# A change to a kernel

A Trainium2 kernel in raw Bass. Each change is traced through the code before it is run; then its result is given, and at the end why.

## The inputs

From the reference program:

~~~python
D_MODEL = 1024
BATCH = 1
SEQ = 256
DEPTH = 2
GRID_W = 64
CTX_LEN = 256
HEAD_DIM = 64
MIX_WIDTH = 1024
N_MOD = 9
FFN_HIDDEN = 2816
NORM_EPS = 1e-6
FOURIER_GROUPS = 4
FOURIER_WIDTH = FOURIER_GROUPS * HEAD_DIM
GLA_HEADS = 6
GLA_DK = 64
GLA_DV = 128
GLA_GATE_RANK = 16
GLA_TAU = 16.0
GLA_CHUNK = 64
CONV_GROUPS = 4
CONV_WIDTH = CONV_GROUPS * HEAD_DIM
CONV_TAPS = 3
DIFF_HEADS = 6
DIFF_DV = 2 * HEAD_DIM
Q_BLOCK = 128
ROPE_THETA = 10000.0
ROPE_AXIS_DIM = HEAD_DIM // 2
N_EVEN = (DEPTH + 1) // 2
N_ODD = DEPTH // 2
EVEN_SPLITS = (FOURIER_WIDTH, GLA_HEADS * GLA_DK, GLA_HEADS * GLA_DK, GLA_HEADS * GLA_DV, GLA_HEADS * GLA_DV, GLA_GATE_RANK, GLA_GATE_RANK)
EVEN_IN = sum(EVEN_SPLITS)
ODD_SPLITS = (CONV_WIDTH, CONV_WIDTH, CONV_WIDTH, DIFF_HEADS * 2 * HEAD_DIM, DIFF_HEADS * 2 * HEAD_DIM, DIFF_HEADS * DIFF_DV)
ODD_IN = sum(ODD_SPLITS)
N_MIXERS = 2
RET_QK_DIM = 256
RET_HEADS = D_MODEL // RET_QK_DIM
RET_V_DIM = 2 * RET_QK_DIM
RET_CHUNK = 128
def setup_inputs(seed=0):
    out = dict(first_inputs(seed))
    for name, value in second_inputs(seed + 1).items():
        if name != "x":
            out[name + "_2"] = value
    return out
def setup_inputs(seed=0):
    import zlib
    import numpy as np
    out = dict(_drawn_inputs(seed))
    spreads = {}
    factors = {'ada_b': 2.928,
     'norm_ffn1': 4.454,
     'norm_ffn2': 4.954,
     'gla_gate_b': 6.765,
     'gla_norm': 5.666,
     'conv_b': 187.438,
     'lambda_q1': 8.0,
     'lambda_k1': 8.0,
     'lambda_q2': 3.47,
     'diff_norm': 25.463,
     'rel_bias_2': 5.267}
    for name, (base, spread) in spreads.items():
        noise = np.random.default_rng([zlib.crc32(name.encode()), seed]).standard_normal(out[name].shape)
        drawn = base * np.exp(spread * noise) if base else spread * noise
        out[name] = jnp.asarray(drawn.astype(out[name].dtype))
    for name, factor in factors.items():
        out[name] = (out[name] * factor).astype(out[name].dtype)
    return out
~~~

## The kernel

This version passes the check below. Parts that the changes do not touch are left out, as marked.

~~~python
import math
from contextlib import ExitStack
import numpy as np
import concourse.bass as bass
from concourse import mybir
P = 128
F32 = mybir.dt.float32
F32R = mybir.dt.float32r
ALU = mybir.AluOpType
ACT = mybir.ActivationFunctionType
AX = mybir.AxisListType.X
D = 1024
KC = D // P
T = 256
TB = T // P
# ... lines 16 to 19 left out
EPS_LN = 1e-5
MODS = 9
GLA_HEADS, GLA_DK, GLA_DV, GLA_CHUNK, GLA_TAU = 6, 64, 128, 64, 16.0
# ... lines 23 to 26 left out
ATT_HEADS, ATT_GROUPS = 16, 3
# ... lines 28 to 47 left out
        self.name, self.sem, self.step, self.value, self.at = name, sem, step, 0, {}
# ... lines 49 to 51 left out
    def then_inc(self, signal, *events):
        signal.value += signal.step
        for event in events:
            assert self.ins is None or signal.at[event] == signal.value, (signal.name, event)
            assert self.ins is not None or event not in signal.at, (signal.name, event)
            signal.at[event] = signal.value
        if self.ins is not None:
            self.ins.then_inc(signal.sem, signal.step)
class Engine:
# ... lines 61 to 65 left out
    def wait_ge(self, signal, event):
        if self.eng is None:
            return
        n = signal.at[event]
        if n > self.waited.get(signal.name, 0):
            self.eng.wait_ge(signal.sem, n)
            self.waited[signal.name] = n
    def matmul(self, out, lhsT, rhs, start, stop, loose=False):
        return Issued(self.eng and self.eng.matmul(out, lhsT, rhs, start=start, stop=stop, skip_group_check=loose))
    def transpose(self, out, in_):
        return Issued(self.eng and self.eng.transpose(out, in_, self.k.ident[:, :]))
    def activation(self, out, in_, func, scale=1.0, bias=0.0, accum=None):
        if accum is None:
            return Issued(self.eng and self.eng.activation(out, in_, func, bias=bias, scale=scale))
        return Issued(self.eng and self.eng.activation(out, in_, func, bias=bias, scale=scale, accum_out=accum))
    def tensor_tensor(self, out, a, b, op):
        return Issued(self.eng and self.eng.tensor_tensor(out, a, b, op))
    def tensor_scalar(self, out, a, s1, op0, s2=None, op1=None):
        if s2 is None:
            return Issued(self.eng and self.eng.tensor_scalar(out, a, s1, None, op0))
        return Issued(self.eng and self.eng.tensor_scalar(out, a, s1, s2, op0, op1))
    def scalar_tensor_tensor(self, out, a, s, b, op0, op1):
        return Issued(self.eng and self.eng.scalar_tensor_tensor(out, a, s, b, op0, op1))
    def running_sum(self, out, keep, a):
        return Issued(self.eng and self.eng.tensor_tensor_scan(out, keep, a, 0.0, ALU.mult, ALU.add))
    def reciprocal(self, out, a):
        return Issued(self.eng and self.eng.reciprocal(out, a))
# ... lines 93 to 100 left out
    def bank(self, name, signal, event, hold=False, of=None):
        if of is not None:
            b = of[self.turns.get(of, 0) % len(of)]
            self.turns[of] = self.turns.get(of, 0) + 1
        else:
            while self.turn in self.holds:
                self.turn = (self.turn + 1) % 8
            b = self.turn
            self.turn = (b + 1) % 8
        if hold:
            self.holds.add(b)
        if b in self.used:
            self.wait_ge(*self.used[b])
        self.used[b] = (signal, event)
        self.k.bank_at[name] = b
        return self.k.psum[b]
# ... lines 117 to 120 left out
        self.tag, self.hi, self.lo = tag, hi, lo
class Unit:
    pass
class Kernel:
    def small(self, name, a=0, b=None):
        s, e = SMALL_AT[name]
        return self.small_t[:, s + a:(e if b is None else s + b)]
    def mod(self, layer, part):
        at = (layer * MODS + part) * KC
        return self.mod_t[:, at:at + KC, :]
    def place(self, name, at, shape, dtype=F32):
# ... lines 132 to 135 left out
    def out_of(self, name):
        return self.psum[self.bank_at[name]]
# ... lines 138 to 141 left out
def take(e, name, w, k0, kn, c0, cn, split=True, book=False, summed=False):
# ... lines 143 to 146 left out
        u.name, u.index, u.kn, u.cn, u.split, u.summed = name, len(k.stream), kn, cn, split, summed
# ... lines 148 to 204 left out
def project(e, u, c, x, n, bank, ks=range(KC), k0=0, start=True, stop=True):
    for kk in ks:
# ... lines 207 to 221 left out
    for kk in order[1:]:
        if kk in aside:
# ... lines 224 to 233 left out
    for kk in range(KC):
# ... lines 235 to 240 left out
        bank = e.bank(names[q], *taken[q])
# ... lines 242 to 247 left out
SUM_HALVES = [(part, h) for f in ("a0", "b0", "a1") for part in SUM_PARTS[f] for h in range(2)]
# ... lines 249 to 252 left out
    at = FOLDED.index(part)
# ... lines 254 to 262 left out
    layer, at = divmod(part, MODS)
    u = take(e, ("ada", part, c), k.io["ada_w"][layer], 0, KC, at * D + c * 256, 256, split=False)
    e.wait_ge(k.scalar, "cs")
    bank = e.bank(("ada", part), k.scalar, ("ada", part), hold=True) if c == 0 else k.out_of(("ada", part))
    for kk in range(KC):
        g = kk % 4
        mm = e.matmul(bank[32 * g:32 * g + 32, 0:256], k.cs[:, kk, 6 - 2 * c:38 - 2 * c], u.raw[:, kk, :], c == 0 and kk < 4,
                      c == 3 and kk >= 4, loose=True)
# ... lines 271 to 285 left out
    bank = e.bank(("fold", part), k.vector, ("mod", part))
# ... lines 287 to 289 left out
        mm = e.matmul(bank[:, 8 * j:8 * j + 8], k.ada_rows[:, rows_buffer(part), j * P:(j + 1) * P], k.fold[:, :], True, True)
# ... lines 291 to 320 left out
def dve_mod(e, part):
    k = e.k
    at = part * KC
    e.wait_ge(k.product, ("fold", part))
    e.wait_ge(k.load("small"), "small")
    bias = k.small("ada_b", at, at + KC).rearrange("p (c j o) -> p j c o", j=2, o=1).broadcast_to([P, 2, 4, 2])
    e.tensor_tensor(k.mod_t[:, at:at + KC, :].rearrange("p (c j) r -> p j c r", j=2),
                    k.out_of(("fold", part))[:, 0:16].rearrange("p (j c r) -> p j c r", j=2, c=4), bias,
                    ALU.add).then_inc(k.vector, ("mod", part))
# ... lines 330 to 342 left out
    layer, at = divmod(part, MODS)
    return take(e, ("sum", part, h, kh), e.k.io["ada_w"][layer], 4 * kh, 4, at * D + h * 512, 512, split=False,
                book=True, summed=True)
def pe_sums(e, f):
# ... lines 347 to 350 left out
    for part, h in sums_done(f, b, 1):
        acc = k.sums[SUM_HALVES.index((part, h)) % 2]
        bank = e.bank(("ada", part), k.scalar, ("ada", part), hold=True) if h == 0 else k.out_of(("ada", part))
        e.wait_ge(k.vector, ("sum", part, h, 1))
        e.wait_ge(k.pooled, "one")
        for i in range(4 * h, 4 * h + 4):
            g, at = i % 4, i // 2 % 2 * 256
            mm = e.matmul(bank[32 * g:32 * g + 32, 0:256], k.sel[:, 7 - i:39 - i], acc[:, i % 2, at:at + 256], h == 0, h == 1,
                          loose=True)
# ... lines 360 to 369 left out
def dve_sums(e, f):
# ... lines 371 to 374 left out
    for n in sum_units(f, b):
        part, h, kh = SUM_PARTS[f][n // 4], n // 2 % 2, n % 2
        u, turn = sum_unit(e, f, n), SUM_HALVES.index((part, h))
        acc = k.sums[turn % 2]
# ... lines 379 to 383 left out
        for kk in range(4):
# ... lines 385 to 418 left out
def act_square(e, nid, kk, n, done):
    k = e.k
    if done is not None:
        e.wait_ge(k.vector, done)
    if kk == 0:
        if nid:
            e.wait_ge(k.product, ("stat", nid - 1))
        e.activation(k.acc[:, 0:n], k.hT[:, 0, 0:n], ACT.Square).then_inc(k.scalar, ("square", nid, 0))
        return
    if kk >= 3:
        e.wait_ge(k.pooled, ("sum", nid, kk - 2))
    e.activation(k.sq[:, kk % 2, 0:n], k.hT[:, kk, 0:n], ACT.Square).then_inc(k.scalar, ("square", nid, kk))
def pool_square_sum(e, nid, n):
    k = e.k
    for kk in range(1, KC - 1):
        e.wait_ge(k.scalar, ("square", nid, kk))
        if kk > 1:
            e.wait_ge(k.pooled, ("sum", nid, kk - 1))
        e.tensor_tensor(k.acc[:, 0:n], k.acc[:, 0:n], k.sq[:, kk % 2, 0:n], ALU.add).then_inc(k.pooled, ("sum", nid, kk))
def pe_rows(e, ncol, outs):
    k = e.k
    for c in range(ncol):
        e.wait_ge(k.vector, ("diag", e.diags))
        e.matmul(outs[c], k.ones[:, :], k.diag[:, e.diags % 4, :], True, True).then_inc(k.product, ("row", e.diags))
        e.diags += 1
def act_std(e, name, ncol, width, eps, stat, done):
    k = e.k
# ... lines 446 to 455 stand in the diff
            e.wait_ge(k.product, ("row", e.diags - 4))
        e.tensor_scalar(k.diag[:, e.diags % 4, :], k.ident[:, :], k.rs2[:, c:c + 1], ALU.mult).then_inc(
            k.vector, ("diag", e.diags))
        e.diags += 1
def pe_keep_busy(e, n):
    k = e.k
    bank = e.bank("spare", None, None)
    del e.used[k.bank_at["spare"]]
    for _ in range(n):
        e.matmul(bank[:, 0:P], k.ident[:, :], k.ones[:, :], True, True)
def pe_rms_rows(e, nid, n, taken):
    k = e.k
    stat = e.bank(("stat", nid), k.scalar, ("std", nid))
    if nid in NORM_STEPS:
        pe_ada_one(e)
    else:
        pe_keep_busy(e, 5)
    e.wait_ge(k.pooled, ("sum", nid, KC - 2))
    for tb in range(n // P):
        e.matmul(stat[:, tb:tb + 1], k.acc[:, tb * P:(tb + 1) * P], k.ones[:, 0:1], tb == 0, False, loose=True)
    e.wait_ge(k.scalar, ("square", nid, KC - 1))
    for tb in range(n // P):
        mm = e.matmul(stat[:, tb:tb + 1], k.sq[:, (KC - 1) % 2, tb * P:(tb + 1) * P], k.ones[:, 0:1], False, True, loose=True)
    mm.then_inc(k.product, ("stat", nid))
# ... lines 480 to 483 left out
    rows = e.bank(("rows", nid), *taken, hold=True)
# ... lines 485 to 487 left out
        take(e, name, w, 0, KC, c0, 256, book=True)
# ... lines 489 to 496 left out
def act_prenorm(e, nid, n, layer, part, first):
# ... lines 498 to 501 left out
    for kk in range(KC):
        for c in range(n // T):
            cs = slice(c * T, (c + 1) * T)
            e.wait_ge(k.vector, ("scaled", nid, kk, c))
# ... lines 506 to 513 left out
def dve_prenorm(e, nid, n, layer, part, gain, first):
# ... lines 515 to 521 left out
    e.scalar_tensor_tensor(k.coef[:, :, :], k.mod(layer, part + 1), 1.0, g, ALU.add, ALU.mult).then_inc(
        k.vector, ("coef", nid))
    e.wait_ge(k.vector, ("coef", nid))
    e.wait_ge(k.product, ("row", e.diags - 1))
    rows = k.out_of(("rows", nid))
    def scaled(kk):
        if kk >= 2:
            e.wait_ge(k.scalar, (("x", nid), "hi", kk - 2))
            e.wait_ge(k.vector, (("x", nid), "lo", kk - 2))
        for c in range(n // T):
            cs = slice(c * T, (c + 1) * T)
            done = [("scaled", nid, kk, c)] + [("scaled", nid, kk)] * (c == n // T - 1)
            e.scalar_tensor_tensor(k.tmp[:, kk % 2, cs], k.hT[:, kk, cs], k.coef[:, kk, c:c + 1], rows[:, cs],
                                   ALU.mult, ALU.mult).then_inc(k.vector, *done)
    scaled(0)
    for kk in range(KC):
# ... lines 538 to 555 left out
def dve_gated(e, stage, half, kk, name, done, n):
    k = e.k
    bank = k.out_of(name)
    e.wait_ge(k.product, done)
    e.wait_ge(k.vector, ("gate", stage))
    for c in range(n // T):
        cs = slice(c * T, (c + 1) * T)
        ins = e.scalar_tensor_tensor(k.hT[:, kk, cs], bank[:, cs], k.gate[:, kk, c:c + 1], k.hT[:, kk, cs],
                                     ALU.mult, ALU.add)
    ins.then_inc(k.vector, ("h", stage, half, kk))
NORMED_BY = {"c0": 0, "att_out": 1, "c1": 2}
def dve_residual(e, stage, half, kk, name, done, first):
    k = e.k
    bank = k.out_of(name)
    e.wait_ge(k.product, done)
    if half == first:
        if stage in NORMED_BY:
            e.wait_ge(k.pooled, ("normed", NORMED_BY[stage], kk))
        ins = e.scalar_tensor_tensor(k.hT[:, kk, 0:T], k.hT[:, kk, 0:T], ALPHA, bank[:, 0:T], ALU.mult, ALU.add)
    else:
        e.wait_ge(k.vector, ("h", stage, half - 1, kk))
        ins = e.tensor_tensor(k.hT[:, kk, 0:T], k.hT[:, kk, 0:T], bank[:, 0:T], ALU.add)
    ins.then_inc(k.vector, ("h", stage, half, kk))
def pool_sum(e, stage, which):
    k = e.k
    for kk in range(KC - 1):
        e.wait_ge(k.vector, ("h", stage, 1, kk))
        if kk:
# ... lines 584 to 589 stand in the diff
    return Operand(tag, k.place("hid_hi", MID, [P, 12, 2 * T], F32R), k.place("hid_lo", MID + 24576, [P, 12, 2 * T], F32R))
def in_name(f, j, base, q):
    return (f, "in", j, base, q)
def out_name(f, half, m):
    return (f, "out", half, m)
def pe_ffn(e, f, w_in, w_out, x, n, between, gate):
    k, e.ada_owed = e.k, True
    for half, (j0, jn) in enumerate(HALVES):
# ... lines 598 to 623 left out
def act_ffn(e, f, n, between, gate, after):
    k, e.ada_owed = e.k, True
    def silu(j, q):
        e.wait_ge(k.product, in_name(f, j, 0, q))
        if j:
            e.wait_ge(k.vector, (f, "gated", j - 2, q))
        e.activation(k.sg[:, q, 0:n], k.out_of(in_name(f, j, 0, q))[:, 0:n], ACT.Silu).then_inc(k.scalar, (f, "silu", j, q))
    def hid_hi(half, j0, j, q):
        hid = hidden(k, (f, half))
        e.wait_ge(k.vector, (f, "gated", j, q))
        if half:
            e.wait_ge(k.product, (out_name(f, 0, KC - 1), 1))
        e.activation(hid.hi[:, j - j0 + q, 0:n], k.tmp[:, q, 0:n], ACT.Copy).then_inc(k.scalar, (hid.tag, "hi", j - j0 + q))
    for half, (j0, jn) in enumerate(HALVES):
        for j in range(j0, j0 + jn, 2):
            act_split(e, (f, "in", j, 0))
            if j == 0:
                for q in range(2):
                    silu(j, q)
                    hid_hi(half, j0, j, q)
            else:
                silu(j, 0)
                silu(j, 1)
                act_split(e, (f, "in", j, 1))
                hid_hi(half, j0, j, 0)
                hid_hi(half, j0, j, 1)
            between(e)
        if half == 0:
            gate(e)
        for c in range(KC // 2):
            act_split(e, (f, "out", half, c, 0))
            act_split(e, (f, "out", half, c, 1))
            after(e, half, 2 * c)
            after(e, half, 2 * c + 1)
            between(e)
def dve_ffn(e, f, n, ahead, between, gate, update):
    k, e.ada_owed = e.k, True
    def gated(half, j0, j, q):
# ... lines 662 to 664 left out
        if j == 0 and f in NORMED_BY:
            e.wait_ge(k.pooled, ("normed", NORMED_BY[f], KC - 1))
# ... lines 667 to 669 left out
        e.tensor_tensor(k.tmp[:, q, 0:n], k.out_of(in_name(f, j, 1, q))[:, 0:n], k.sg[:, q, 0:n], ALU.mult).then_inc(
            k.vector, (f, "gated", j, q))
        e.wait_ge(k.scalar, (hid.tag, "hi", j - j0 + q))
        e.tensor_tensor(hid.lo[:, j - j0 + q, 0:n], k.tmp[:, q, 0:n], hid.hi[:, j - j0 + q, 0:n].bitcast(F32),
                        ALU.subtract).then_inc(k.vector, (hid.tag, "lo", j - j0 + q))
    for half, (j0, jn) in enumerate(HALVES):
# ... lines 676 to 701 left out
def over_tiles(e, s, cols, split, out, between):
    split(e, (s, cols[0]))
# ... lines 704 to 706 left out
    for a, c in enumerate(cols[2:], 2):
        split(e, (s, c))
# ... lines 709 to 715 left out
def act_mix_out(e, s, between, after):
    e.ada_owed = True
    over_tiles(e, s, MIX_COLS, act_split, lambda i, name: after(e, 1, i), between)
# ... lines 719 to 721 left out
def pe_deep_out(e, s, w, x, n):
    k = e.k
    for c in range(KC // 2):
        names = [(s, 256 * c, q) for q in range(2)]
        banks = [e.bank(names[q], k.vector, ("h", s, 1, 2 * c + q)) for q in range(2)]
        for k0 in (0, KC):
            u = take(e, (s, c, k0), w, k0, KC, c * 256, 256)
            for q in range(2):
# ... lines 730 to 739 stand in the diff
        dve_split(e, (s, c, KC))
        for q in range(2):
            update(e, 1, 2 * c + q, (s, 256 * c, q), ((s, 256 * c, q), KC))
# ... lines 743 to 779 stand in the diff
        if split:
            e.activation(k.x2.hi[:, kk, 0:T], k.tmp[:, kk % 2, 0:T], ACT.Identity, bias=bias).then_inc(
                k.scalar, (("ln", which), "hi", kk))
        else:
            e.activation(k.hT[:, kk, 0:T], k.tmp[:, kk % 2, 0:T], ACT.Identity, bias=bias).then_inc(
# ... lines 785 to 813 stand in the diff
        e.wait_ge(k.vector, ("scaled", "ln", which, kk))
        e.tensor_scalar(k.hT[:, kk, 0:T], k.tmp[:, kk % 2, 0:T], k.small("ln_bias", which * KC + kk, which * KC + kk + 1),
                        ALU.add).then_inc(k.pooled, ("normed", which, kk))
def by_chunk(ap):
    return ap.rearrange("p (c i) -> p c i", i=GLA_CHUNK)
# ... lines 819 to 850 left out
        at = 64 * (par ^ hl)
# ... lines 852 to 856 left out
def sp_even_early(e):
    k = e.k
    t = Even(k)
    e.wait_ge(k.pooled, "gw_zeros")
# ... lines 861 to 877 left out
    bank = e.bank("even_g", k.scalar, "zg")
# ... lines 879 to 882 left out
        for tb in range(4):
# ... lines 884 to 907 left out
        bank = e.bank(("gates", m, d), k.vector, ("biased", m, d))
        e.matmul(bank[:, :], t.gw[96:128, d, m * P:(m + 1) * P], t.zg[96:128, :], True, True).then_inc(
            k.product, ("gates", m, d))
def pe_fourier(e, t, c):
    k = e.k
    bank = e.bank(("four_d", c), k.scalar, ("four_y", c))
    for s in range(2):
        along = e.bank(("four_t", 2 * c + s), k.scalar, ("four_a", 2 * c + s))
        e.wait_ge(k.load("four_t"), "four_t")
        e.wait_ge(k.vector, ("rows", 0, 3))
        for tb in range(2):
# ... lines 919 to 926 left out
def pe_pair_inside(e, t, m):
    k = e.k
    for d in range(2):
        bank = e.bank(("keys", m, d), k.scalar, ("ksn", m, d))
        e.wait_ge(k.vector, ("ks", m, d))
        for tb in range(4):
            mm = e.transpose(bank[:, tb * P:(tb + 1) * P], t.ks[:, m, d, tb * P:(tb + 1) * P])
        mm.then_inc(k.product, ("keys", m, d))
    for d in range(2):
        e.wait_ge(k.pooled, ("kd", m, d))
        e.wait_ge(k.vector, ("qd", m, d))
        banks = [e.bank(("inside", m, d, hl), k.vector, ("min", m, d, hl)) for hl in range(2)]
        for tb in range(4):
# ... lines 940 to 945 left out
    e.wait_ge(k.vector, ("rows", 1536, 3))
# ... lines 947 to 956 left out
def pe_pair_outputs(e, t, m):
    k = e.k
    banks = [e.bank(("gla", 2 * m + hl), k.vector, ("normed", "gla", 2 * m + hl), of=EVEN_HEADS) for hl in range(2)]
    for d in range(2):
        e.wait_ge(k.pooled, ("kept", m, d))
        for tb in range(4):
# ... lines 963 to 980 left out
def pe_pair_turn(e, t, m):
    k = e.k
    for hd in (2 * m, 2 * m + 1):
        bank = e.bank(("gla_turn", hd), k.vector, ("gla_y", hd), of=EVEN_HEADS)
        e.wait_ge(k.vector, ("normed", "gla", hd))
        for tb in range(4):
# ... lines 987 to 996 left out
def act_even(e):
# ... lines 998 to 1014 left out
    for c in range(3):
# ... lines 1016 to 1018 left out
        for j in range(2):
# ... lines 1020 to 1022 left out
            e.wait_ge(k.pooled, ("kd", m, 1))
# ... lines 1024 to 1046 left out
        e.activation(l, l, ACT.Ln, bias=k.one[:, 0:1]).then_inc(k.scalar, ("gate_ln", m, d))
# ... lines 1048 to 1078 left out
def act_spreads(e, t, m):
    k = e.k
    for hd in (2 * m, 2 * m + 1):
        e.wait_ge(k.product, ("gla", hd))
        e.wait_ge(k.scalar, ("gla_square", hd - 1, 3) if hd else "root_table")
        for tb in range(4):
# ... lines 1085 to 1088 left out
        e.activation(k.rs[:, 4 * hd:4 * hd + 4], k.rs[:, 4 * hd:4 * hd + 4], ACT.Sqrt, scale=1.0 / GLA_DV,
                     bias=k.eps[:, 0:1]).then_inc(k.scalar, ("gla_std", hd))
# ... lines 1091 to 1102 left out
        at = c0 - 1024
        for tb in range(4):
# ... lines 1105 to 1175 left out
def dve_inside(e, t, m):
# ... lines 1177 to 1180 left out
    for d in range(2):
        a = t.att[m][:, d, :].rearrange("p (a b) -> p a b", b=GLA_CHUNK)
        low = t.lim[:, 2 * d, :, :].broadcast_to([P, 4, GLA_CHUNK])
# ... lines 1184 to 1254 left out
    bank = e.bank(("rope", tag, i), k.vector, ("rope_sin", tag, i))
# ... lines 1256 to 1287 left out
        self.sq = k.place("df_sq", MID + 48192, [P, P])
# ... lines 1289 to 1325 left out
        bank = e.bank((s, col, j), k.scalar, ("raw", "odd", i))
# ... lines 1327 to 1332 left out
        c, tb = divmod(b, 4)
# ... lines 1334 to 1336 left out
        bank = e.bank(("odd_v", c, tb), k.vector, ("odd_v", c, tb), of=ODD_V)
# ... lines 1338 to 1377 left out
    bank = e.bank(("diff_turn", i), k.scalar, ("aT", i), of=ODD_TURN)
    e.wait_ge(k.vector, ("diff_a", i))
    for kb in range(4):
        mm = e.transpose(bank[:, kb * P:(kb + 1) * P], t.e[:, i % t.NS, 0, kb * P:(kb + 1) * P])
# ... lines 1382 to 1385 left out
    g, at = divmod(i, 4)
    bank = e.bank(("diff_o", g), k.vector, ("diff_normed", 4 * g + 3), of=ODD_SUM) if at == 0 else k.out_of(("diff_o", g))
# ... lines 1388 to 1390 left out
        mm = e.matmul(bank[:, at * P:(at + 1) * P], t.aT[:, i % t.NS, kb, :], t.v[:, kb, hd * P:(hd + 1) * P], kb == 0, kb == 3)
# ... lines 1392 to 1394 left out
    bank = e.bank(("diff_f", g), k.vector, (("mix", 1), "lo", 3 + 2 * g), of=ODD_SCORES)
    for i in range(4 * g, 4 * g + 4):
        e.wait_ge(k.vector, ("diff_normed", i))
        mm = e.transpose(bank[:, (i % 4) * P:(i % 4 + 1) * P], t.o[:, i, :])
    mm.then_inc(k.product, ("diff_f", g))
def act_odd(e):
# ... lines 1401 to 1413 left out
        bank = k.out_of((*name, j))
# ... lines 1415 to 1422 left out
    def exp(i):
        for s in range(2):
# ... lines 1425 to 1427 left out
            e.activation(t.e[:, i % t.NS, s, :], k.out_of(("diff", i, s))[:, :], ACT.Exp, scale=HD ** -0.5,
                         bias=t.sc[:, i, 2 + s:3 + s], accum=t.sc[:, i, 4 + s:5 + s]).then_inc(k.scalar, ("diff_exp", i, s))
# ... lines 1430 to 1435 left out
    def squares(g):
        e.wait_ge(k.product, ("diff_o", 4 * g + 3))
        for i in range(4 * g, 4 * g + 4):
            if i:
                e.wait_ge(k.scalar, ("diff_sq", i - 1))
            e.activation(t.sq[:, :], k.out_of(("diff_o", g))[:, (i % 4) * P:(i % 4 + 1) * P], ACT.Square,
                         accum=t.norm[:, 0, i:i + 1]).then_inc(k.scalar, ("diff_sq", i))
    def root(g):
        e.wait_ge(k.vector, ("diff_spread", g))
        e.activation(t.norm[:, 1, 4 * g:4 * g + 4], t.norm[:, 0, 4 * g:4 * g + 4], ACT.Sqrt, scale=1.0 / (2 * HD),
                     bias=k.eps[:, 0:1]).then_inc(k.scalar, ("diff_std", g))
# ... lines 1447 to 1481 left out
def dve_odd(e):
# ... lines 1483 to 1501 left out
    def spread(g):
# ... lines 1503 to 1508 left out
    def normed(g):
# ... lines 1510 to 1518 left out
    def low(g):
        e.wait_ge(k.scalar, (("mix", 1), "hi", 3 + 2 * g))
        e.scalar_tensor_tensor(t.out.lo[:, 2 + 2 * g:4 + 2 * g, :],
                               k.out_of(("diff_f", g))[:, :].rearrange("p (a b) -> p a b", a=2), k.lam[:, 6:7],
                               t.out.hi[:, 2 + 2 * g:4 + 2 * g, :].bitcast(F32), ALU.mult, ALU.subtract).then_inc(
                                   k.vector, *[(("mix", 1), "lo", 2 + 2 * g + h) for h in range(2)])
    e.tensor_scalar(k.lam[:, 6:7], k.small("diff_norm"), 1.0 - LAM_INIT, ALU.mult).then_inc(k.vector, "diff_gain")
    for b in range(12):
        c, tb = divmod(b, 4)
# ... lines 1528 to 1602 left out
class Retention:
# ... lines 1604 to 1614 left out
        self.S = k.place("rt_S", XN + 16384, [P, RET_HEADS, 384])
        self.y = k.place("rt_y", XN + 22528, [P, 2, TB, RET_DV])
        self.sq = k.place("rt_sq", XN + 30720, [P, RET_DV])
        self.out = Operand("ret", k.place("rt_hi", MID, [P, 16, T], F32R), k.place("rt_lo", MID + 32768, [P, 16, T], F32R))
        self.dst = [(self.q if m < 8 else self.k)[:, m % 8, :] for m in range(16)]
    def sums(self, hd, tb=None):
        return self.sc[:, hd, 0, :] if tb is None else self.sc[:, hd, 0, tb:tb + 1]
    def neg_mean(self, hd, tb=None):
        return self.sc[:, hd, 1, :] if tb is None else self.sc[:, hd, 1, tb:tb + 1]
    def spread(self, hd, tb=None):
        return self.sc[:, hd, 2, :] if tb is None else self.sc[:, hd, 2, tb:tb + 1]
    def rstd(self, hd, tb=None):
# ... lines 1627 to 1653 left out
        for tb in range(TB):
# ... lines 1655 to 1671 left out
    bank = e.bank(("ret_s", hd), k.vector, ("ret_S", hd))
    e.wait_ge(k.vector, ("turned", "ret", 15))
    for jb, (i0, i1, at) in enumerate(((0, T, 0), (P, T, T))):
# ... lines 1675 to 1683 left out
    bank = e.bank(("ret_o", hd, 0), k.scalar, ("ret_y", hd, 0))
    e.matmul(bank[:, :], t.S[:, hd, 0:P], t.v[:, 0, vs], True, True).then_inc(k.product, ("ret_o", hd, 0))
    bank = e.bank(("ret_o", hd, 1), k.scalar, ("ret_y", hd, 1))
# ... lines 1687 to 1691 left out
        bank = e.bank(("ret_t", hd, i), k.vector, ("ret_gated", hd, i))
# ... lines 1693 to 1708 left out
        for tb in range(TB):
# ... lines 1710 to 1716 left out
        for tb in range(TB):
# ... lines 1718 to 1722 left out
        e.activation(t.rstd(hd), t.spread(hd), ACT.Sqrt, scale=1.0 / RET_DV, bias=k.eps[:, 1:2]).then_inc(
            k.scalar, ("ret_std", hd))
# ... lines 1725 to 1766 left out
        for tb in range(TB):
# ... lines 1768 to 1793 left out
        for tb in range(TB):
# ... lines 1795 to 1816 left out
class Dilated:
# ... lines 1818 to 1832 left out
        self.bias = [[k.hT[:, 3 * h:3 * h + 3, T:2 * T] for h in range(2)], [bias1[:, h, :, :] for h in range(2)]]
# ... lines 1834 to 1837 left out
        at = (2 if r == 0 else 0) + h
        return self.sc[:, p, at:at + 1]
    def den(self, p, r, h=None):
        at = 6 if r == 0 else 4
        return self.sc[:, p, at:at + 2] if h is None else self.sc[:, p, at + h:at + h + 1]
    def inv(self, p, r, h=None):
        at = 10 if r == 0 else 8
        return self.sc[:, p, at:at + 2] if h is None else self.sc[:, p, at + h:at + h + 1]
    def rows(self, p, r, h):
# ... lines 1847 to 1852 left out
    at = 3 * (s // 2) + 2 * (s % 2)
# ... lines 1854 to 1898 left out
        bank = e.bank(("att_v", j, g), k.vector, ("att_v", j, g), of=ATT_SUM)
        for tb in range(TB):
# ... lines 1901 to 1928 left out
    pe_tiles(e, "att_out", k.io["attn_w_out"], MIX_COLS, t.out, T, taken, lambda e: None,
             {5: last_but_one, 6: lambda e: pe_att_values(e, t, t.PAIRS - 1)})
# ... lines 1931 to 1952 left out
    bank = e.bank(("att_t", p, r), k.scalar, ("pT", p, r), of=ATT_TURN)
# ... lines 1954 to 1962 left out
        bank = e.bank(("att_t", p, 3 + h), k.scalar, ("pT", p, 3 + h), of=ATT_TURN)
# ... lines 1964 to 1969 left out
    bank = e.bank(("att_o", p), k.scalar, ("att_taken", p), of=ATT_SUM)
# ... lines 1971 to 1998 left out
        bank = k.out_of(("att_t", p, r))
# ... lines 2000 to 2099 left out
def dve_att_sums0(e, t, p):
    k = e.k
    for h in range(2):
# ... lines 2103 to 2105 left out
        e.scalar_tensor_tensor(t.rows(p, 0, h), k.out_of(("att_s", p, h, 2))[:, 0:3 * P].rearrange("p (g c) -> p g c", g=3),
                               HD ** -0.5, t.bias[p][h][:, :, ::-1][:, :, P:T], ALU.mult, ALU.add).then_inc(
                                   k.vector, ("att_sum", p, h, 2))
    for h in range(2):
        e.wait_ge(k.vector, ("att_sum", p, h, 2))
        e.minus_max(t.neg_max(p, 0, h), t.rows(p, 0, h).rearrange("p g c -> p (g c)")).then_inc(k.vector, ("att_max", p, 0, h))
def pool_dilated(e):
    k = e.k
    t = Dilated(k)
    for p in range(t.PAIRS):
        for r in (1, 0):
            for h in range(2):
                E = t.rows(p, r, h)
                e.wait_ge(k.vector, ("att_inv", p, r))
                e.tensor_scalar(E, E, t.inv(p, r, h), ALU.mult).then_inc(k.pooled, ("att_p", p, r, h))
# ... lines 2121 to 2124 left out
def pe_start(e, x):
# ... lines 2126 to 2132 left out
    stat = e.bank(("stat", 0), k.scalar, ("std", 0))
# ... lines 2134 to 2136 left out
    mm.then_inc(k.product, ("stat", 0))
    rows = e.bank(("rows", 0), k.vector, ("scaled", 0, KC - 1), hold=True)
# ... lines 2139 to 2188 left out
def act_start(e):
    k, n = e.k, 2 * T
    for kk in range(KC):
        e.wait_ge(k.load(f"hT{kk // 2}"), "hT")
# ... lines 2193 to 2195 left out
        e.activation(out, k.hT[:, kk, 0:n], ACT.Square).then_inc(k.scalar, ("square", 0, kk))
# ... lines 2197 to 2199 left out
    for c in range(4):
# ... lines 2201 to 2205 left out
        for kk in range(2 * c, 2 * c + 2):
            e.wait_ge(k.vector, ("scaled", 0, kk))
# ... lines 2208 to 2211 left out
def dve_start(e):
    k, n = e.k, 2 * T
    for kk in range(1, KC):
        e.wait_ge(k.scalar, ("square", 0, kk))
        if kk > 1:
            e.wait_ge(k.vector, ("first_sum", kk - 1))
        e.tensor_tensor(k.acc[:, 0:n], k.acc[:, 0:n], k.sq[:, kk % 2, 0:n], ALU.add).then_inc(k.vector, ("first_sum", kk))
# ... lines 2219 to 2221 left out
    rows = k.out_of(("rows", 0))
    def low(kk):
        e.wait_ge(k.scalar, (("x", 0), "hi", kk))
        for r in range(2):
            cs = slice(r * T, (r + 1) * T)
            ins = e.scalar_tensor_tensor(k.x.lo[:, kk, cs], k.tmp[:, kk % 2, cs], k.mod(0, 0)[:, kk, r:r + 1],
                                         k.x.hi[:, kk, cs].bitcast(F32), ALU.add, ALU.subtract)
        ins.then_inc(k.vector, (("x", 0), "lo", kk))
    for c in range(4):
# ... lines 2231 to 2233 left out
        for part in (1, 0):
            bias = k.small("ada_b", part * KC + 2 * c, part * KC + 2 * c + 2).rearrange("p (k o) -> p k o", o=1)
            e.tensor_tensor(k.mod(0, part)[:, chunks, :], sums[:, :, 1 - part, :], bias.broadcast_to([P, 2, 2]), ALU.add).then_inc(
# ... lines 2237 to 2239 left out
        e.scalar_tensor_tensor(k.coef[:, chunks, :], k.mod(0, 1)[:, chunks, :], 1.0, gain, ALU.add, ALU.mult).then_inc(
            k.vector, ("first_coef", c))
        e.wait_ge(k.vector, ("first_coef", c))
        if c == 0:
            e.wait_ge(k.product, ("row", e.diags - 1))
        for kk in range(2 * c, 2 * c + 2):
# ... lines 2246 to 2252 left out
            ins.then_inc(k.vector, ("scaled", 0, kk))
            low(kk)
def pe_program(e):
    k, io = e.k, e.k.io
    e.wait_ge(k.load("ident"), "ident")
    e.wait_ge(k.load("small"), "small")
    e.wait_ge(k.pooled, "one")
# ... lines 2260 to 2279 left out
    for l in range(2):
# ... lines 2281 to 2284 left out
        pe_ffn(e, f"c{l}", io["ffn_w_up"][l], io["ffn_w_down"][l], Operand(("ln", 2 * l), k.x2.hi, k.x2.lo), T,
               lambda e: None, lambda e: None)
        pe_layer_norm(e, 2 * l + 1)
def act_program(e):
    k = e.k
    e.wait_ge(k.load("small"), "small")
    e.wait_ge(k.pooled, "cs_zeros")
    e.activation(k.cs[:, :, 6:8], k.small("cond").rearrange("p (k c) -> p k c", c=2), ACT.Silu).then_inc(k.scalar, "cs")
    for l, n2 in ((0, 2 * T), (1, T)):
        nid = 3 * l
        def after(stage, nid, n, last):
            def squares(e, half, kk):
                if half == last:
                    act_square(e, nid, kk, n, ("h", stage, half, kk))
            return squares
# ... lines 2300 to 2303 left out
        act_ffn(e, f"a{l}", 2 * T, lambda e: act_between(e, f"a{l}"), lambda e: None, after(f"a{l}", nid + 1, 2 * T, 1))
        act_prenorm(e, nid + 1, 2 * T, l, 3, ("odd", 768) if l else ("even", 256))
        (act_odd if l else act_even)(e)
        act_mix_out(e, ("mix", l), act_ada_step, after(("mix", l), nid + 2, n2, 1))
        act_prenorm(e, nid + 2, n2, l, 6, (f"b{l}", "in", 0, 0))
        act_ffn(e, f"b{l}", n2, lambda e: act_between(e, f"b{l}"), lambda e: None, after(f"b{l}", nid + 3, n2, 1))
    act_std(e, 6, TB, D, EPS_RMS, k.out_of(("stat", 6)), ("stat", 6))
    for kk in range(KC):
# ... lines 2312 to 2324 stand in the diff
    e.wait_ge(k.load("small"), "small")
    e.wait_ge(k.load("ident"), "ident")
    for l, n2 in ((0, 2 * T), (1, T)):
        def gated(stage, n):
            return lambda e, half, kk, name, done: dve_gated(e, stage, half, kk, name, done, n)
# ... lines 2330 to 2344 left out
    dve_diags(e, 6, TB)
    e.wait_ge(k.product, ("row", e.diags - 1))
    for kk in range(KC):
        e.scalar_tensor_tensor(k.hT[:, kk, 0:T], k.hT[:, kk, 0:T], k.small("final_norm", kk, kk + 1),
                               k.out_of(("rows", 6))[:, 0:T], ALU.mult, ALU.mult).then_inc(k.vector, ("final_norm", kk))
        e.wait_ge(k.scalar, (("x", 6), "hi", kk))
        e.tensor_tensor(k.x2.lo[:, kk, :], k.hT[:, kk, 0:T], k.x2.hi[:, kk, :].bitcast(F32), ALU.subtract).then_inc(
# ... lines 2352 to 2363 left out
def pool_program(e):
    k = e.k
    e.memset(k.cs[:, :, :], 0.0).then_inc(k.pooled, "cs_zeros")
# ... lines 2367 to 2372 left out
    e.memset(k.one[:, :], 1.0).then_inc(k.pooled, "one")
# ... lines 2374 to 2383 left out
    e.memset(k.mean, 1.0 / D).then_inc(k.pooled, "mean")
# ... lines 2385 to 2390 left out
def sp_program(e):
    k, io = e.k, e.k.io
    e.dma_start(k.small_t[:, :], io["small"]).then_inc(k.load("small"), "small")
    for i in range(4):
        e.dma_start(k.hT[:, 2 * i:2 * i + 2, :], io["hT"][:, 2 * i:2 * i + 2, :]).then_inc(k.load(f"hT{i}"), "hT")
# ... lines 2396 to 2403 left out
    for kk in range(0, KC, 2):
        e.wait_ge(k.scalar, ("normed", 3, kk + 1))
        e.dma_start(io["out"][:, kk:kk + 2, :], k.hT[:, kk:kk + 2, 0:T]).then_inc(k.load("out"), ("out", kk))
    e.wait_ge(k.load("out"), ("out", KC - 2))
def build(nc, io):
    with ExitStack() as ctx:
# ... lines 2410 to 2415 left out
        k.hT, k.small_t, k.ident = sb("hT", [P, KC, 2 * T]), sb("small", [P, SMALL_N]), sb("ident", [P, P])
        k.ones, k.eps, k.one = sb("ones", [P, P]), sb("eps", [P, 2]), sb("one", [P, 1])
        k.cs, k.fold, k.mod_t = sb("cs", [P, KC, 38]), sb("fold", [P, 8]), sb("mod", [P, 2 * MODS * KC, 2])
        k.sel = sb("sel", [P, 39])
        k.mean = k.cs[:, :, :].rearrange("p k c -> p (k c)")[:, 0:P]
        k.coef, k.gate, k.rs, k.rs2 = sb("coef", [P, KC, 2]), sb("gate", [P, KC, 2]), sb("rs", [P, 24]), sb("rs2", [P, 24])
        k.diag, k.lam = sb("diag", [P, 4, P]), sb("lam", [P, 8])
        k.raw = sb("w_raw", [P, NRAW, UNIT])
        k.whi, k.wlo = sb("w_hi", [P, NSPLIT, UNIT], F32R), sb("w_lo", [P, NSPLIT, UNIT], F32R)
        k.work = (nc.sbuf_base + 31) // 32 * 32
        assert k.work + WORK <= nc.sbuf_top
# ... lines 2427 to 2432 stand in the diff
        k.ada_rows = k.place("ada_rows", TEMPS + 14336, [P, 2, 256])
        k.sums = [k.place(f"sums{i}", MID + 49152 + 4096 * i, [P, 2, 512]) for i in range(2)]
        k.x2 = Operand(None, k.place("x2_hi", XN, [P, KC, T], F32R), k.place("x2_lo", XN + 8192, [P, KC, T], F32R))
        k.x = Operand(None, k.place("x_hi", XN, [P, KC, 2 * T], F32R), k.place("x_lo", XN + 16384, [P, KC, 2 * T], F32R))
        k.product = Signal("product", sem("s_product"))
        k.scalar, k.w_hi = Signal("scalar", sem("s_scalar")), Signal("w_hi", sem("s_w_hi"))
        k.vector, k.w_lo = Signal("vector", sem("s_vector")), Signal("w_lo", sem("s_w_lo"))
        k.pooled = Signal("pooled", sem("s_pooled"))
        k.raw_in = [Signal(f"raw{i}", sem(f"s_raw{i}"), 16) for i in range(NRAW)]
        k.bias_in = [Signal(f"bias{i}", sem(f"s_bias{i}"), 16) for i in range(4)]
        k.loads, k.bank_at = {}, {}
        k.stream, k.split, k.units, k.others = [], [], {}, []
        counting = [True]
        def after(ahead, others):
            if counting[0]:
                k.others.append((len(k.stream) + ahead, others))
        k.after = after
# ... lines 2450 to 2452 left out
        for signal in (k.product, k.scalar, k.w_hi, k.vector, k.w_lo, k.pooled, *k.raw_in, *k.bias_in, *k.loads.values()):
# ... lines 2454 to 2470 left out
def shape_constants():
# ... lines 2472 to 2493 left out
    row, col = (tok // 64).astype(f), (tok % 64).astype(f)
# ... lines 2495 to 2540 left out
def kernel(**inp):
# ... lines 2542 to 2544 left out
    small = {
# ... lines 2546 to 2568 left out
    rows = nc.dram_tensor("bias_rows", [ATT_GROUPS, ATT_HEADS, 384], F32, kind="Internal")
# ... lines 2570 to 2575 left out
~~~

## The check

Each version is built for the chip and then run in the instruction-level simulator with its race detector on. The run must end, and the outputs must be finite and agree with the reference within bounds. A version can fail by a data race, a semaphore race, a deadlock, NaN or inf, wrong values, a read of memory that it has not written, or a refusal by the build. The simulator fills memory that was never written with NaN and refuses most reads of bytes that still belong to an earlier tile. The race detector takes semaphore waits and drains, with what follows from them, as order. Queue order serves between TensorE's matmuls and transposes, except in the row-tile case below; on another engine it does not order a compute instruction's write after an earlier compute instruction's read, whatever the distance. It also counts as data races, when nothing orders them, two engines on one PSUM bank and 32-partition quadrant, reads included; two matmuls from different row tiles of one tiling mode into one bank and quadrant; and two Pool instructions in which different Q7 cores both read or both write the same 16 partitions, the cores being counted from each operand's start partition. A wait on an engine's compute instruction covers its earlier compute instructions. Most reads of SBUF or PSUM bytes last written under another tensor's name are refused, padding included.

## Change 1, to the kernel above

~~~diff
--- before.py
+++ after.py
@@ -446,10 +446,10 @@
     e.wait_ge(k.product, done)
     e.activation(k.rs[:, 0:ncol], stat[:, 0:ncol], ACT.Sqrt, scale=1.0 / width,
                  bias=k.eps[:, 0:1] if eps == EPS_RMS else k.eps[:, 1:2]).then_inc(k.scalar, ("std", name))
-def dve_diags(e, name, ncol):
+def dve_diags(e, name, ncol, std=None):
     k = e.k
     e.wait_ge(k.scalar, ("std", name))
-    e.reciprocal(k.rs2[:, 0:ncol], k.rs[:, 0:ncol]).then_inc(k.vector, ("rstd", name))
+    e.reciprocal(k.rs2[:, 0:ncol], k.rs[:, 0:ncol] if std is None else std).then_inc(k.vector, ("rstd", name))
     e.wait_ge(k.vector, ("rstd", name))
     for c in range(ncol):
         if e.diags >= 4:
@@ -584,6 +584,10 @@
             e.wait_ge(k.pooled, ("total", which, kk - 1))
             e.tensor_tensor(k.acc[:, 0:T], k.acc[:, 0:T], k.hT[:, kk, 0:T], ALU.add).then_inc(
                 k.pooled, ("total", which, kk))
+            e.wait_ge(k.scalar, ("square", "ln", which, kk))
+            if kk > 1:
+                e.wait_ge(k.pooled, ("spread", which, kk - 1))
+            e.tensor_tensor(k.spread, k.spread, k.sq[:, kk % 2, 0:T], ALU.add).then_inc(k.pooled, ("spread", which, kk))
         else:
             e.tensor_copy(k.acc[:, 0:T], k.hT[:, 0, 0:T]).then_inc(k.pooled, ("total", which, 0))
 def hidden(k, tag):
@@ -730,10 +734,12 @@
                 project(e, u, q * P, x, n, banks[q], range(k0, k0 + KC), k0, k0 == 0, k0 == KC).then_inc(
                     k.product, (names[q], k0))
             u.last = (names[1], k0)
-def act_deep_out(e, s):
+def act_deep_out(e, s, after):
     for c in range(KC // 2):
         act_split(e, (s, c, 0))
         act_split(e, (s, c, KC))
+        after(e, 1, 2 * c)
+        after(e, 1, 2 * c + 1)
 def dve_deep_out(e, s, update):
     for c in range(KC // 2):
         dve_split(e, (s, c, 0))
@@ -743,37 +749,51 @@
 LN_STAGES = ("ret_out", "c0", "att_out", "c1")
 def pe_layer_norm(e, which):
     k = e.k
-    bank = e.bank(("mean", which), k.vector, ("centred", which, KC - 2))
-    stat = e.bank(("ln_stat", which), k.scalar, ("std", ("ln", which)))
+    bank = e.bank(("mean", which), k.vector, ("centred", which, KC - 1))
+    means = e.bank(("ln_means", which), k.scalar, ("mean_squared", which))
+    stat = e.bank(("ln_stat", which), k.vector, ("varied", which))
     rows = e.bank(("ln_rows", which), k.vector, ("scaled", "ln", which, KC - 1), hold=True)
+    tokens = [slice(tb * P, (tb + 1) * P) for tb in range(TB)]
     e.wait_ge(k.pooled, ("total", which, KC - 2))
     e.wait_ge(k.pooled, "mean")
+    for tb in range(TB):
+        e.matmul(means[:, tb:tb + 1], k.acc[:, tokens[tb]], k.mean[:, 0:1], tb == 0, False, loose=True)
+    e.wait_ge(k.pooled, ("spread", which, KC - 2))
+    for tb in range(TB):
+        e.matmul(stat[:, tb:tb + 1], k.spread[:, tokens[tb]], k.mean[:, 0:1], tb == 0, False, loose=True)
+    e.wait_ge(k.vector, ("h", LN_STAGES[which], 1, KC - 1))
+    for tb in range(TB):
+        mm = e.matmul(means[:, tb:tb + 1], k.hT[:, KC - 1, tokens[tb]], k.mean[:, 0:1], False, True, loose=True)
+    mm.then_inc(k.product, ("mean_column", which))
+    e.wait_ge(k.scalar, ("square", "ln", which, KC - 1))
+    for tb in range(TB):
+        mm = e.matmul(stat[:, tb:tb + 1], k.sq[:, (KC - 1) % 2, tokens[tb]], k.mean[:, 0:1], False, True, loose=True)
+    mm.then_inc(k.product, ("square_column", which))
     e.matmul(bank[:, 0:T], k.mean, k.acc[:, 0:T], True, False)
-    e.wait_ge(k.vector, ("h", LN_STAGES[which], 1, KC - 1))
     e.matmul(bank[:, 0:T], k.mean, k.hT[:, KC - 1, 0:T], False, True).then_inc(k.product, ("mean", which))
-    pe_keep_busy(e, 6)
-    for kk in range(0, KC, 2):
-        e.wait_ge(k.scalar, ("spread", which, kk))
-        for j in range(2):
-            for tb in range(TB):
-                at = j * T + tb * P
-                mm = e.matmul(stat[:, tb:tb + 1], k.sq[:, kk // 2 % 2, at:at + P], k.ones[:, 0:1], kk + j + tb == 0, kk + j == KC - 1,
-                              loose=True)
-        mm.then_inc(k.product, ("var", which, kk))
-    pe_keep_busy(e, 6)
     pe_rows(e, TB, [rows[:, tb * P:(tb + 1) * P] for tb in range(TB)])
     if which < 3:
-        pe_keep_busy(e, 6)
+        pe_keep_busy(e, 4)
     e.release(("ln_rows", which))
+def act_ln_square(e, which, kk):
+    k = e.k
+    if kk == 0:
+        e.activation(k.rs[:, 8:9], k.eps[:, 1:2], ACT.Sqrt).then_inc(k.scalar, ("root_table", which))
+    e.wait_ge(k.vector, ("h", LN_STAGES[which], 1, kk))
+    if kk == 0 and which:
+        e.wait_ge(k.product, ("square_column", which - 1))
+    if kk >= 3:
+        e.wait_ge(k.pooled, ("spread", which, kk - 2))
+    out = k.sq[:, kk % 2, 0:T] if kk else k.spread
+    e.activation(out, k.hT[:, kk, 0:T], ACT.Square).then_inc(k.scalar, ("square", "ln", which, kk))
 def act_layer_norm(e, which, split=True):
     k = e.k
-    for kk in range(0, KC, 2):
-        e.wait_ge(k.vector, ("centred", which, kk))
-        if kk >= 4:
-            e.wait_ge(k.product, ("var", which, kk - 4))
-        e.activation(k.sq[:, kk // 2 % 2, :].rearrange("p (k n) -> p k n", k=2), k.hT[:, kk:kk + 2, 0:T],
-                     ACT.Square).then_inc(k.scalar, ("spread", which, kk))
-    act_std(e, ("ln", which), TB, D, EPS_LN, k.out_of(("ln_stat", which)), ("var", which, KC - 2))
+    e.wait_ge(k.product, ("mean_column", which))
+    e.activation(k.rs[:, 0:TB], k.out_of(("ln_means", which))[:, 0:TB], ACT.Square).then_inc(k.scalar, ("mean_squared", which))
+    e.wait_ge(k.vector, ("clamped", which))
+    e.activation(k.rs[:, 6:6 + TB], k.rs[:, 4:4 + TB], ACT.Sqrt, bias=k.eps[:, 1:2]).then_inc(k.scalar, ("std", ("ln", which)))
+    if which in (0, 2):
+        e.activation(k.rs[:, 8:9], k.eps[:, 1:2], ACT.Silu).then_inc(k.scalar, ("silu_table", which))
     for kk in range(KC):
         bias = k.small("ln_bias", which * KC + kk, which * KC + kk + 1)
         e.wait_ge(k.vector, ("scaled", "ln", which, kk))
@@ -785,29 +805,42 @@
                 k.scalar, ("normed", which, kk))
 def dve_layer_norm(e, which, split=True):
     k = e.k
+    stat = k.out_of(("ln_stat", which))
+    e.wait_ge(k.product, ("square_column", which))
+    e.wait_ge(k.scalar, ("mean_squared", which))
+    e.tensor_tensor(k.rs[:, 2:2 + TB], stat[:, 0:TB], k.rs[:, 0:TB], ALU.subtract).then_inc(k.vector, ("varied", which))
+    e.wait_ge(k.vector, ("varied", which))
+    e.tensor_scalar(k.rs[:, 4:4 + TB], k.rs[:, 2:2 + TB], 0.0, ALU.max).then_inc(k.vector, ("clamped", which))
+    dve_diags(e, ("ln", which), TB, k.rs[:, 6:6 + TB])
+    rows = k.out_of(("ln_rows", which))
     e.wait_ge(k.product, ("mean", which))
-    mean = k.out_of(("mean", which))[:, 0:T].rearrange("p (o n) -> p o n", o=1).broadcast_to([P, 2, T])
-    for kk in range(0, KC, 2):
-        e.tensor_tensor(k.hT[:, kk:kk + 2, 0:T], k.hT[:, kk:kk + 2, 0:T], mean, ALU.subtract).then_inc(
-            k.vector, ("centred", which, kk))
-    dve_diags(e, ("ln", which), TB)
-    e.wait_ge(k.product, ("row", e.diags - 1))
-    rows = k.out_of(("ln_rows", which))
-    for kk in range(KC):
+    mean = k.out_of(("mean", which))[:, 0:T]
+    def centred(kk):
+        e.tensor_tensor(k.hT[:, kk, 0:T], k.hT[:, kk, 0:T], mean, ALU.subtract).then_inc(k.vector, ("centred", which, kk))
+    def scaled(kk):
         gain = k.small("ln_gain", which * KC + kk, which * KC + kk + 1)
-        bias = k.small("ln_bias", which * KC + kk, which * KC + kk + 1)
         if kk >= 2:
+            e.wait_ge(k.pooled if split else k.scalar, ("normed", which, kk - 2))
             if split:
-                e.wait_ge(k.pooled, ("normed", which, kk - 2))
                 e.wait_ge(k.vector, (("ln", which), "lo", kk - 2))
-            else:
-                e.wait_ge(k.scalar, ("normed", which, kk - 2))
+        e.wait_ge(k.vector, ("centred", which, kk))
         e.scalar_tensor_tensor(k.tmp[:, kk % 2, 0:T], k.hT[:, kk, 0:T], gain, rows[:, 0:T], ALU.mult, ALU.mult).then_inc(
             k.vector, ("scaled", "ln", which, kk))
+    def low(kk):
+        bias = k.small("ln_bias", which * KC + kk, which * KC + kk + 1)
+        e.wait_ge(k.scalar, (("ln", which), "hi", kk))
+        e.scalar_tensor_tensor(k.x2.lo[:, kk, 0:T], k.tmp[:, kk % 2, 0:T], bias, k.x2.hi[:, kk, 0:T].bitcast(F32),
+                               ALU.add, ALU.subtract).then_inc(k.vector, (("ln", which), "lo", kk))
+    centred(0)
+    e.wait_ge(k.product, ("row", e.diags - 1))
+    scaled(0)
+    for kk in range(1, KC):
+        centred(kk)
+        scaled(kk)
         if split:
-            e.wait_ge(k.scalar, (("ln", which), "hi", kk))
-            e.scalar_tensor_tensor(k.x2.lo[:, kk, 0:T], k.tmp[:, kk % 2, 0:T], bias, k.x2.hi[:, kk, 0:T].bitcast(F32),
-                                   ALU.add, ALU.subtract).then_inc(k.vector, (("ln", which), "lo", kk))
+            low(kk - 1)
+    if split:
+        low(KC - 1)
 def pool_layer_norm(e, which):
     k = e.k
     for kk in range(KC):
@@ -2312,13 +2345,18 @@
         e.wait_ge(k.vector, ("final_norm", kk))
         e.activation(k.x2.hi[:, kk, :], k.hT[:, kk, 0:T], ACT.Copy).then_inc(k.scalar, (("x", 6), "hi", kk))
     act_retention(e)
-    act_deep_out(e, "ret_out")
+    def squares(which):
+        def after(e, half, kk):
+            if half == 1:
+                act_ln_square(e, which, kk)
+        return after
+    act_deep_out(e, "ret_out", squares(0))
     for l in range(2):
         if l:
             act_dilated(e)
-            act_mix_out(e, "att_out", lambda e: None, lambda e, half, kk: None)
+            act_mix_out(e, "att_out", lambda e: None, squares(2))
         act_layer_norm(e, 2 * l)
-        act_ffn(e, f"c{l}", T, lambda e: None, lambda e: None, lambda e, half, kk: None)
+        act_ffn(e, f"c{l}", T, lambda e: None, lambda e: None, squares(2 * l + 1))
         act_layer_norm(e, 2 * l + 1, split=l == 0)
 def dve_program(e):
     k = e.k
@@ -2427,6 +2465,7 @@
         k.placed = {}
         k.psum = [ctx.enter_context(nc.psum_tensor(f"bank{i}", [P, 512], F32)) for i in range(8)]
         k.acc = k.place("acc", TEMPS, [P, 2 * T])
+        k.spread = k.acc[:, T:2 * T]
         k.sq = k.place("sq", TEMPS + 2048, [P, 2, 2 * T])
         k.tmp = k.place("tmp", TEMPS + 6144, [P, 2, 2 * T])
         k.sg = k.sq2 = k.place("sg", TEMPS + 10240, [P, 2, 2 * T])
~~~

### Trace

1. The diff, hunk by hunk.
- `dve_diags`: optional `std` source for the reciprocal into `k.rs2`.
- `pool_sum`: GpSimd adds `k.sq[:, kk % 2, 0:T]` into `k.spread`; event `("spread", which, kk)` on `pooled`.
- `act_deep_out`: calls `after` for chunks 2c and 2c+1.
- `pe_layer_norm`: new bank `means`, column matmuls into `means` and `stat`, events `mean_column` and `square_column`, `var` loop and two `pe_keep_busy` calls removed.
- `act_ln_square` (new) and `act_layer_norm`: squares of uncentred `hT`; `k.rs` columns 0:2, 6:8, 8:9.
- `dve_layer_norm`: `varied`, `clamped`, per-chunk `centred`, `low` deferred by one chunk.
- `act_program`: `squares(which)` hooked into four stages.
- `build`: `k.spread = k.acc[:, T:2 * T]`.

2. `k.spread`. It is a view of `acc`, bytes 1024 to 2047 past TEMPS, ending where `sq` begins (TEMPS + 2048); no space is added. ScalarE writes it first at kk=0 (`out = ... if kk else k.spread`). Pool's add at kk=1 waits `("square", "ln", which, 1)`, which covers square 0. For which ≥ 1 the overwrite waits `("square_column", which - 1)`, a matmul issued after the ones reading `k.spread`. For which=0 the last users belong to norm 6 or earlier, and `act_std(e, 6, ...)` waited `("stat", 6)`, which followed `("sum", 6, KC - 2)`.

3. `k.sq` ring. Slots: kk=1→1, 2→0, 3→1, 7→1. Square 3 waits `("spread", which, 1)`, the reader of slot 1; square 7 waits spread 5. Pool runs kk=1..6 (`range(KC - 1)`), so slot 0 is last read by spread 6 and slot 1 (square 7) by TensorE. The next norm's squares 1 and 2 follow the wait on `square_column`, which TensorE issued after waiting spread 6; both slots are released by it. Whether `Retention` or `Dilated` scratch overlaps TEMPS is in lines left out.

4. Does `centred(kk)` overwrite `hT[:, kk]` under the new readers? `dve_layer_norm` opens with the wait on `square_column`; that matmul waited square 7, covering ScalarE's squares 0 to 7, and follows the `mean_column` reads of `hT[:, 7]`. The second `mean` matmul also reads `hT[:, KC - 1]`, and `e.wait_ge(k.product, ("mean", which))` stands before `centred(0)`. Pool's reads of `hT` are covered through `("total", which, 6)`.

5. PSUM groups. In `means`, tb=0 has start True, tb=1 start False. The Trainium skill, "PSUM — Partial Sum Buffer", states that a first matmul clears the written-bits of the whole bank on the quadrants it writes, and that a matmul without the flag overwrites where bits are clear. All 128 partitions are written, so column 1 is overwritten; the chunk 7 matmuls then accumulate on both columns. `stat` is a separate bank with the same pattern, so interleaving disturbs neither group. Operands are fp32 [128,128] against `k.mean[:, 0:1]` = 1/D, read after `e.wait_ge(k.pooled, "mean")`.

6. Bank readers and turns. `means` is read only by ScalarE (`mean_squared`), `stat` only by VectorE (`varied`), `bank` only by VectorE up to `centred` 7; each release event matches its last reader. Turn b: mean, b+1 means, b+2 stat, b+3 rows (held), b+4 spare. Previously spares took three turns. After `c0`/`c1` the four waits are on out banks m=0..3 of the second half, all already issued; `pe_keep_busy` waits for its bank's last user before deleting the entry. `bank()` handles any rotation, and each wait names a read of work already issued on TensorE.

7. `k.rs` columns, TB=2. Columns 0:2: ScalarE writes, VectorE reads after `mean_squared`. 2:4: written at `varied`, read after the wait on it. 4:6: read by Sqrt after `clamped`. 6:8: read by the reciprocal after `("std", ("ln", which))`. Next round: `mean_squared`(w+1) follows ScalarE's waits on `scaled`(w), which cover `varied`(w) and `rstd`(w); VectorE's rewrite of 4:6 follows its wait on `std`(w). Its rewrite of 2:4 after its own read in `clamped`(w) is ordered by the wait on `rstd`(w), a later VectorE event. For which=0 the earlier read of 0:2 (reciprocal of norm 6) is covered by ScalarE's `final_norm` waits.

8. Column 8: two ScalarE writes with no reader, so is write-after-write ordered? Root(w) to silu(w): ScalarE waits `clamped`(w), VectorE waited `mean_squared`(w), a later ScalarE instruction than root(w), so root is covered. Silu(0) to root(1): `silu` in `act_ffn` waits `(f, "gated", j - 2, q)`; `gated` reads `k.sg`, so its wait on the silu event is needed by the passing code (lines 662 to 669 left out), and the printed wait on `(hid.tag, "hi", ...)` orders each later `gated` after ScalarE work newer than silu(0). Root(1) to root(2): ScalarE waited `clamped`(1). Earlier GLA use of `k.rs[:, 8:12]` lies several stages back, behind `act_prenorm` waits on VectorE. Whether `Retention` or `Dilated` use `k.rs` is left out; the printed accessors use `self.sc`. `root_table` as a tuple differs from the string event, so no assert trips.

9. Deadlock in the producing stages? ScalarE now waits `("h", stage, 1, 2c)` after `act_split` of units (c,0) and (c,KC). VectorE emits those `h` after splitting the same two units, needing TensorE work on tile c. `act_ffn` and `act_mix_out` already carried such hooks with `act_square`. Pool's spread kk needs square kk, square kk needs spread kk−2: no cycle. Pool's place between `pool_layer_norm` and `pool_sum` is left out; Pool already waited `h` there.

10. Deadlock in the norm? TensorE: `mean_column`, `square_column`, `mean`, then `pe_rows` waiting `diag`. ScalarE: `mean_squared`, then waits `clamped`. VectorE: `varied`, `clamped`, waits `std`, diags, waits `mean`, `centred(0)`, waits the last `row`. Each wait names an event issued earlier in that chain.

11. `tmp` ring with deferred `low`. VectorE order: s0, c1, s1, low0, c2, s2, low1, ... s7, low6, low7. `scaled(2)` rewrites slot 0 after `normed` 0 (Pool) and `lo` 0, which is issued before it and which waited ScalarE's `hi` 0; all three readers are covered. With split False it waits ScalarE's `normed` kk−2. The write of `hT[:, kk]` by Pool or ScalarE waits `scaled` kk, which follows `centred` kk by an explicit wait. `centred` and `scaled` each take one PSUM input.

12. Values. The variance is E[x²] − mean², clamped at 0, then Sqrt with scale 1 and `k.eps[:, 1:2]`; `stat` already carries 1/D. `means` and `stat` are both token-on-partition columns. Cancellation in fp32 matters only where the mean over 1024 features far exceeds the spread; nothing printed points that way, and the clamp excludes NaN.

13. Weighing. No printed access is unordered and no wait cycle appears. The riskiest new accesses are ScalarE's early writes of `k.sq` and `k.spread`, closed by `e.wait_ge(k.product, ("square_column", which - 1))` and the `spread` kk−2 wait; a remaining risk is overlap with attention scratch in unprinted lines, then rounding. The version is expected to pass.

Verdict before the run: it passes the check (chance of passing: 76 in 100).

### Result

The version passed the check. It also gave the right result on a Trainium2 chip.

## Why change 1 passed

A near version failed with a data race:

~~~text
PsumBankConflict: PSUM bank conflict (core 0): Activation READ(bank7) and the earlier PE WRITE(bank7) both use PSUM bank 7, partitions 0-31, and nothing orders them: the earlier instruction is PE instruction #10765 and engine Activation is only synchronized with PE instructions through #10763.
Prior Instruction I-13234 :  PE Matmult out=[dt.float32@bank7_set+3:[[512, 128], [1, 1]]] in=[dt.float32@cs_set:[[304, 128], [1, 1]], dt.float32@sq_50_set+640:[[1024, 128], [1, 128]]] start_tensor_calc=False stop_tensor_calc=True tile_size=(128, 128) tile_position=(0, 0)  update:S[s_product]++1
[cut]
~~~

From that version to this one (the hunks that bear on the fault; one other is left out):

~~~diff
--- before.py
+++ after.py
@@ -751,4 +751,5 @@
     k = e.k
     bank = e.bank(("mean", which), k.vector, ("centred", which, KC - 1))
+    means = e.bank(("ln_means", which), k.scalar, ("mean_squared", which))
     stat = e.bank(("ln_stat", which), k.vector, ("varied", which))
     rows = e.bank(("ln_rows", which), k.vector, ("scaled", "ln", which, KC - 1), hold=True)
@@ -757,15 +758,15 @@
     e.wait_ge(k.pooled, "mean")
     for tb in range(TB):
-        e.matmul(stat[:, tb:tb + 1], k.acc[:, tokens[tb]], k.mean[:, 0:1], tb == 0, False, loose=True)
+        e.matmul(means[:, tb:tb + 1], k.acc[:, tokens[tb]], k.mean[:, 0:1], tb == 0, False, loose=True)
     e.wait_ge(k.pooled, ("spread", which, KC - 2))
     for tb in range(TB):
-        e.matmul(stat[:, TB + tb:TB + tb + 1], k.spread[:, tokens[tb]], k.mean[:, 0:1], False, False, loose=True)
+        e.matmul(stat[:, tb:tb + 1], k.spread[:, tokens[tb]], k.mean[:, 0:1], tb == 0, False, loose=True)
     e.wait_ge(k.vector, ("h", LN_STAGES[which], 1, KC - 1))
     for tb in range(TB):
-        mm = e.matmul(stat[:, tb:tb + 1], k.hT[:, KC - 1, tokens[tb]], k.mean[:, 0:1], False, True, loose=True)
+        mm = e.matmul(means[:, tb:tb + 1], k.hT[:, KC - 1, tokens[tb]], k.mean[:, 0:1], False, True, loose=True)
     mm.then_inc(k.product, ("mean_column", which))
     e.wait_ge(k.scalar, ("square", "ln", which, KC - 1))
     for tb in range(TB):
-        mm = e.matmul(stat[:, TB + tb:TB + tb + 1], k.sq[:, (KC - 1) % 2, tokens[tb]], k.mean[:, 0:1], False, True, loose=True)
+        mm = e.matmul(stat[:, tb:tb + 1], k.sq[:, (KC - 1) % 2, tokens[tb]], k.mean[:, 0:1], False, True, loose=True)
     mm.then_inc(k.product, ("square_column", which))
     e.matmul(bank[:, 0:T], k.mean, k.acc[:, 0:T], True, False)
@@ -788,7 +789,6 @@
 def act_layer_norm(e, which, split=True):
     k = e.k
-    stat = k.out_of(("ln_stat", which))
     e.wait_ge(k.product, ("mean_column", which))
-    e.activation(k.rs[:, 0:TB], stat[:, 0:TB], ACT.Square).then_inc(k.scalar, ("mean_squared", which))
+    e.activation(k.rs[:, 0:TB], k.out_of(("ln_means", which))[:, 0:TB], ACT.Square).then_inc(k.scalar, ("mean_squared", which))
     e.wait_ge(k.vector, ("clamped", which))
     e.activation(k.rs[:, 6:6 + TB], k.rs[:, 4:4 + TB], ACT.Sqrt, bias=k.eps[:, 1:2]).then_inc(k.scalar, ("std", ("ln", which)))
~~~

The change has two engines read norm statistics from PSUM at different times. ScalarE reads the means after `e.wait_ge(k.product, ("mean_column", which))`, while TensorE may still be issuing the two `square_column` matmuls. That wait covers only the matmuls up to `mean_column`.

The deciding rule comes from the check and from the Trainium skill, "PSUM — Partial Sum Buffer": two engines on one bank and 32-partition quadrant collide, even at disjoint columns, and the chip raises an error. The line that keeps it right is `means = e.bank(("ln_means", which), k.scalar, ("mean_squared", which))`. It gives the means a bank that TensorE does not write after `mean_column` until `mean_squared` is signalled. VectorE reads `stat` only after waiting on `square_column`.

In the near version the means sat in `stat[:, 0:TB]` and the squares in `stat[:, TB + tb:TB + tb + 1]` of the same bank. The message names I-13234, a write to `bank7_set+3` from `sq_50_set+640`. Column 3 is TB + 1, and 640 = 512 + 128 is slot 1, token block 1, so it is the last `square_column` matmul. Activation was synchronized through #10763; #10765 is two later, matching TB = 2 matmuls. The message is cut before it names the reader, but #10763 is then the `mean_column` matmul, and the ScalarE read of `stat` that follows that wait in the near version is the `mean_squared` Square. The near version on a chip: not run.

The trace in hindsight. Steps 5 and 6 carried the case: `stat` "is a separate bank", and `means` is read only by ScalarE, `stat` only by VectorE. They argued it from accumulation groups and bank release; the overlap of ScalarE's read with the `square_column` writes was not put as a question, and step 13 ranked the `k.sq` and `k.spread` writes as riskiest. Steps 3, 6, 8 and 9 rested partly on left-out lines (scratch overlap, the bank turns before the norm, other users of `k.rs`, Pool's order). The pass settles those doubts for the check, and the right result on the chip settles step 12's cancellation doubt for these inputs.

To carry over. When a change packs several matmul results into PSUM and an engine reads one on an early event, list the matmuls issued after that event and check that none writes the same bank and quadrant. Disjoint columns do not separate them; a separate bank or a wait on the last write does.
